# A change to a kernel

A Trainium2 kernel in raw Bass. Each change is traced through the code before it is run; then its result is given, and at the end why.

## The inputs

From the reference program:

~~~python
D_MODEL = 1024
BATCH = 1
SEQ = 512
DEPTH = 2
GRID_W = 64
CTX_LEN = 256
HEAD_DIM = 64
ROPE_THETA = 10000.0
Q_BLOCK = 128
MLA_HEADS = 8
MLA_Q_RANK = 256
MLA_KV_RANK = 128
MLA_NOPE = 64
MLA_ROPE = 32
MLA_V = 64
SWA_HEADS = 8
SWA_KV_HEADS = 2
SWA_GROUP = SWA_HEADS // SWA_KV_HEADS
WINDOW = 128
DIFF_HEADS = D_MODEL // (2 * HEAD_DIM)
D_FF = 2816
ALPHA = (2 * DEPTH) ** 0.25
BETA = (8 * DEPTH) ** -0.25
LN_EPS = 1e-5
RMS_EPS = 1e-6
NEG_INF = -1e30
N_EVEN = (DEPTH + 1) // 2
N_ODD = DEPTH // 2
EVEN_Q_SIZES = (MLA_Q_RANK, SWA_HEADS * HEAD_DIM)
EVEN_KV_SIZES = (MLA_KV_RANK, MLA_ROPE, SWA_KV_HEADS * HEAD_DIM, SWA_KV_HEADS * HEAD_DIM)
EVEN_Q_COLS = sum(EVEN_Q_SIZES)
EVEN_IN = EVEN_Q_COLS + sum(EVEN_KV_SIZES)
EVEN_OUT = MLA_HEADS * MLA_V + SWA_HEADS * HEAD_DIM
DIFF_QK_COLS = DIFF_HEADS * 2 * HEAD_DIM
ODD_IN = 3 * DIFF_QK_COLS
ODD_OUT = DIFF_HEADS * 2 * HEAD_DIM
DEPTH_2 = 1
SSM_WIDTH = D_MODEL // 2
SSM_GROUP = 16
SSM_STATE = 64
DT_MIN = 1e-3
def setup_inputs(seed=0):
    out = dict(first_inputs(seed))
    for name, value in second_inputs(seed + 1).items():
        if name != "x":
            out[name + "_2"] = value
    return out
def setup_inputs(seed=0):
    import zlib
    import numpy as np
    out = dict(_drawn_inputs(seed))
    spreads = {}
    factors = {'b_mod': 7.227,
     'ln1_g': 2.992,
     'ln1_b': 2.835,
     'ln2_g': 3.077,
     'ffn_conv_b': 8.0,
     'mla_q_norm': 8.0,
     'mla_w_qb': 5.814,
     'mla_kv_norm': 8.0,
     'swa_sink': 31.842,
     'diff_lam_q1': 8.0,
     'diff_lam_k1': 5.751,
     'diff_lam_q2': 38.0,
     'diff_lam_k2': 64.0,
     'diff_subln_g': 64.0,
     'mix_norm_g_2': 2.919,
     'ssm_lam_re_2': 200.0,
     'q_norm_g_2': 29.467,
     'k_norm_g_2': 30.691,
     'cmp_pe_2': 12.269,
     'ffn_norm_g_2': 13.573,
     'ln2_b': 4.091,
     'ssm_lam_im_2': 42.776,
     'ssm_b_re_2': 57.928,
     'ssm_b_im_2': 57.464,
     'ssm_c_re_2': 57.408,
     'ssm_c_im_2': 57.296,
     'ssm_log_dt_2': 44.368}
    for name, (base, spread) in spreads.items():
        noise = np.random.default_rng([zlib.crc32(name.encode()), seed]).standard_normal(out[name].shape)
        drawn = base * np.exp(spread * noise) if base else spread * noise
        out[name] = jnp.asarray(drawn.astype(out[name].dtype))
    for name, factor in factors.items():
        out[name] = (out[name] * factor).astype(out[name].dtype)
    return out
~~~

## The kernel

This version passes the check below. Parts that the changes do not touch are left out, as marked.

~~~python
import math
from contextlib import ExitStack
import numpy as np
import concourse.bass as bass
from concourse import mybir
F32 = mybir.dt.float32
F32R = mybir.dt.float32r
I32 = mybir.dt.int32
ALU = mybir.AluOpType
ACT = mybir.ActivationFunctionType
AX_X = mybir.AxisListType.X
P = 128
D = 1024
KD = D // P
S, L = 512, 256
T = S + L
# ... lines 17 to 19 left out
HD = 64
MLA_H, NOPE, ROPE = 8, 64, 32
MLA_D = NOPE + ROPE
SWA_H, KV_H = 8, 2
DIFF_H = 8
# ... lines 25 to 32 left out
NSA_H = 8
# ... lines 34 to 37 left out
HALF = 12
# ... lines 39 to 48 left out
    for half, ms in halves():
# ... lines 50 to 58 left out
def mod1_chunks(half, m, down=False):
    if down:
        step = HALF - 1 + m if half == 0 else None
    else:
        step = m - 1 if half == 0 else m - 1 + KD
    steps_ = MF - 1 + KD
# ... lines 65 to 75 stand in the diff
EARLY = 2 * KD
def mod_steps():
    steps, given = [], {0: EARLY, 1: 0}
    def step(where, layer, n):
# ... lines 80 to 86 left out
    for half, ms in halves():
# ... lines 88 to 100 left out
    for key in IN2:
# ... lines 102 to 116 left out
CONSTS = [("ident", 128), ("rot64", 128), ("rot32", 32), ("cos64", S), ("sin64", S),
# ... lines 118 to 120 left out
    at, out = 0, {}
# ... lines 122 to 126 left out
C_AT, C_N = columns(CONSTS)
def build(nc, io, known):
# ... lines 129 to 134 left out
    with ExitStack() as ctx:
        def sb(name, shape, dt=F32):
            return ctx.enter_context(nc.sbuf_tensor(name, shape, dt))
        X = sb("X", [P, KD, T])
# ... lines 139 to 142 left out
        Y = sb("Y", [P, Y_N])
# ... lines 144 to 147 left out
        C = sb("C", [P, C_N])
        PR = sb("PR", [P, P_N])
        MOD = sb("MOD", [P, 2, 48, 2])
        silu_c = sb("silu_c", [P, KD, 32])
        stat = sb("stat", [P, 128])
        MT = sb("MT", [P, 2, 2 * P])
        DECAY = sb("DECAY", [P, SSM_T])
        eps = sb("eps", [P, 3])
        LNC = sb("LNC", [P, 32])
        PSA = ctx.enter_context(nc.psum_tensor("PSA", [P, PS_RING, 1024], F32))
        PSF = PSA[:].rearrange("p a b -> p (a b)")
        PS = [PSA[:, i, :] for i in range(PS_RING)] + [PSF[:, 3584:4096], PSF[:, 3072:3584],
                                                       PSF[:, 512:1024], PSF[:, 1536:2048],
                                                       PSF[:, 2560:3072]]
        PAIR_T = PSF[:, 2048:3584]
        def const(name, rows=slice(0, P)):
            a, n = C_AT[name]
            return C[rows, a:a + n]
        def par(name, lo=0, n=None, rows=slice(0, P)):
            a, m = P_AT[name]
            return PR[rows, a + lo:a + lo + (m - lo if n is None else n)]
        def sem(name):
            return ctx.enter_context(nc.semaphore(name))
# ... lines 171 to 197 left out
        gate_begun = sem("gate_begun")
# ... lines 199 to 204 stand in the diff
        kcmp_squared = sem("kcmp_squared")
# ... lines 206 to 215 left out
        params_landed = sem("params_landed")
# ... lines 217 to 223 stand in the diff
        row_max = sem("row_max")
# ... lines 225 to 234 left out
        psum_filled = [sem(f"psum_filled{i}") for i in range(len(PS))]
        psum_drained = [sem(f"psum_drained{i}") for i in range(len(PS))]
        weights_landed = [sem(f"weights_landed{i}") for i in range(W_RING)]
        steps = {"act_step": 0, "dve_step": 0, "pool_step": 0, "rounded": 0, "split": 0}
        given = {}
        def one(name, key=None):
            given[name] = given.get(name, 0) + 1
            known[name, key] = given[name]
            return 1
        def value(name, key=None):
            return known.get((name, key), 1)
        def take(key, at=None):
            if at is None:
                given["jobs"] = given.get("jobs", -1) + 1
                at = given["jobs"] % PS_RING
            given["slot", at] = given.get(("slot", at), 0) + 1
            known["job", key] = (at, given["slot", at])
        def slot(key):
            return known.get(("job", key), (0, 1))[0]
        def turn(key):
            return known.get(("job", key), (0, 1))[1]
# ... lines 256 to 281 left out
        def part(buf, at, *dims):
            n = int(np.prod(dims))
            v = buf[:, at:at + n]
            if len(dims) == 1:
                return v
            names = "abcd"[:len(dims)]
            return v.rearrange(f"p ({' '.join(names)}) -> p {' '.join(names)}",
                               **dict(zip(names, dims)))
# ... lines 290 to 313 left out
        MEANS = {T: part(Y, 16896, P), S: HTMP[:, 0, S:S + P]}
        ROOTS = {T: part(Y, 17024, P), S: HTMP[:, 0, S + P:T]}
        ROOTS2, MIX_SUM = HTMP[:, 1, S:S + P], HTMP[:, 1, S + P:T]
        SQUARES = {"ln1_0": (part(Y, 10240, KD, S), part(Y, 8192, KD, L)),
# ... lines 318 to 322 left out
        for m, at, rest in ((4, 0, 7680), (5, 2048, 8192), (6, 4096, 8704), (7, 10240, 17664)):
# ... lines 324 to 330 left out
        for chunk, buf, at in ((("up", 0, 1), YS, 12288), (("gate", 0, 2), YS, 14336),
                               (("diff_in", 3), YS, 10240), (("diff_in", 4), YS, 12288),
                               (("up", 1, 1), HS, 8192), (("gate", 1, 2), HS, 10240),
                               (("in2", "u", 3), YS, 0), (("in2", "cb", 0), YS, 2048),
                               (("up", 2, 1), YS, 16384), (("gate", 2, 2), YS, 12288)):
            HOMES[chunk] = part(buf, at, 2, CHUNK)
        LN_SCALE, LN_SHIFT = (LNC[:, a:a + 16].rearrange("p (k s) -> p k s", s=2) for a in (0, 16))
# ... lines 338 to 346 left out
        GC = part(Y, 24 * T, 3, T)
# ... lines 348 to 355 stand in the diff
        CB = part(Y, 6144, 4, S)
        EC = (part(Y, 5120, 2, S), part(Y, 11264, 2, S))
        XB = (part(Y, 2048, 2, S), part(Y, 3072, 2, S))
        VB, ZB = part(Y, 18432, 2, S), part(Y, 19456, 2, S)
# ... lines 360 to 367 stand in the diff
        ETMP = part(C, spare + S, S)
        EA = MT[:].rearrange("p a b -> p (a b)").rearrange("p (c i a) -> p c i a", c=2, i=SSM_T)
        EB = silu_c[:].rearrange("p a b -> p (a b)").rearrange("p (c i a) -> p c i a", c=2, i=SSM_T)
        HID = part(Y, 15872, 2, P)
# ... lines 372 to 377 left out
        BP = {3: BB, 2: part(H32, 8192, 2, SSM_T, 32), 1: part(H32, 9216, 2, SSM_T, 32)}
# ... lines 379 to 382 left out
        NP = [part(Y, at, 1024) for at in (8192, 9216, 10240, 14848)]
        NPT = (part(Y, 11264, 1024), part(Y, 13824, 1024))
        PC = part(Y, 12288, 4, 8, 16)
        PCT = part(Y, 12800, S)
        VC = part(Y, 13312, 8, HD)
# ... lines 388 to 421 left out
        PASSES = {key: range(0 if key == "ln1_0" else 4, KD)
# ... lines 423 to 474 left out
        def nsa_width(u):
            return (u[2] + 1) * P
# ... lines 477 to 494 left out
        def _(sp):
# ... lines 496 to 507 left out
            for c in range(3, len(wplan)):
                if c == W_RING:
                    sp.dma_start(C[:], io["consts"]).then_inc(consts_landed, 16)
# ... lines 511 to 522 left out
        def _(pe):
            def mm(out, lhsT, rhs, first, last):
                return pe.matmul(out, lhsT, rhs, start=first, stop=last)
# ... lines 526 to 1076 left out
            pe.wait_ge(psum_drained[3], given["slot", 3])
# ... lines 1078 to 1113 left out
            def chunk_inputs(q):
                keys = [("bu", q, h) for h in range(2)]
# ... lines 1116 to 1121 left out
                for ri in range(2):
                    for j in range(STEP):
                        for r in range(4):
                            key, rows = keys[r // 2], slice(32 * r, 32 * r + 32)
# ... lines 1126 to 1130 left out
            def lag_kernels():
# ... lines 1132 to 1136 left out
                for later in range(2):
                    if later:
                        pe.wait_ge(observed, value("observed", 2))
                    for q in range(4):
                        for ri in range(2):
                            for r in range(4):
                                i, rows = 4 * q + r, slice(32 * r, 32 * r + 32)
# ... lines 1144 to 1168 left out
                ins.then_inc(psum_filled[slot(key)], 1)
            HIDDEN_AT = ((4, 6), (7, 8))
# ... lines 1171 to 1179 stand in the diff
                        take(key, at)
                        if turn(key) > 1:
                            pe.wait_ge(psum_drained[slot(key)], turn(key) - 1)
                chunk = ("cmp1", which, part_)
                pe.wait_ge(weights_landed[w_slot(*chunk)], w_turn(*chunk))
                w = W[:, w_slot(*chunk), :].rearrange("p (j c) -> p j c", c=256)
                for m, key in enumerate(keys):
                    for j in range(4):
                        ins = mm(PS[slot(key)][:, 0:32], w[:, j, m * P:(m + 1) * P], XKV[:, which, 4 * part_ + j, :],
                                 part_ == j == 0, part_ == j == 3)
                    if part_ == 3:
                        ins.then_inc(psum_filled[slot(key)], 1)
                if part_ < 3:
# ... lines 1193 to 1206 stand in the diff
                for m in range(2):
                    pe.wait_ge(psum_drained[slot(("hidden", 0, m))], turn(("hidden", 0, m)))
                project(("kcmp",), lambda k: wk[:, k, :], 2, lambda k, lo, n: HK[:, k, :], ((0, 32, 0),), at=7)
            def compressed_values():
                wv = W[:, w_slot("cmp2"), 256:384].rearrange("p (k c) -> p k c", k=2)
                for m in range(2):
                    pe.wait_ge(psum_drained[slot(("hidden", 1, m))], turn(("hidden", 1, m)))
                project(("vcmp",), lambda k: HID[:, k, :], 2, lambda k, lo, n: wv[:, k, :], ((0, HD, 0),), at=8)
                w_last_job(("vcmp",), "cmp2")
# ... lines 1216 to 1231 stand in the diff
            def compressed_turned():
                key = ("cmp_turned",)
                pe.wait_ge(cmp_weights, value("cmp_weights"))
                take(key, 5)
# ... lines 1236 to 1242 left out
            def values_and_gates(between):
# ... lines 1244 to 1250 left out
                for c in range(3):
# ... lines 1252 to 1266 left out
                    else:
# ... lines 1268 to 1278 stand in the diff
                if n == 3:
# ... lines 1280 to 1312 stand in the diff
                take(key, 2)
# ... lines 1314 to 1322 left out
            def nsa_output(u, n):
# ... lines 1324 to 1329 left out
                outs = [PS[slot(key)][HD * t:HD * t + HD, i * P:(i + 1) * P] for t in range(2)]
                if b == 0:
                    for t in range(2):
                        mm(outs[t], VC[:, 2 * p + t, :], PCT[:, i * P:(i + 1) * P], True, False)
                pe.wait_ge(psum_drained[slot((u, "turned"))], turn((u, "turned")))
# ... lines 1335 to 1345 stand in the diff
                if n == 1:
# ... lines 1347 to 1375 left out
        def _(act):
            def link(ins):
                n = steps["act_step"] = steps["act_step"] + 1
                ins.then_inc(act_step, 1)
                act.wait_ge(act_step, n)
            def copy_out(key, dst, rows=slice(0, P), lo=0, n=T, scale=1.0, func=ACT.Copy):
# ... lines 1382 to 1391 stand in the diff
                act.wait_ge(weights_landed[c % W_RING], 16 * (c // W_RING + 1))
# ... lines 1393 to 1404 left out
            def round_input(key, k, src, dst):
                act.wait_ge(input_made, value("input_made", (key, k)))
                act.activation(dst, src, ACT.Copy).then_inc(input_rounded, one("input_rounded", (key, k)))
            def norm_of(key):
# ... lines 1409 to 1411 left out
                def square_of(r, k):
                    lo, n, _ = ranges[r]
                    if pre:
                        tile_ = made_by(key, r, k)
                        act.wait_ge(psum_drained[slot(tile_)], turn(tile_))
                    elif k == KD - 1:
                        at = 5 if r else 4
                        act.wait_ge(psum_drained[at], turn((key, "spread", "mean", r)))
                    else:
                        act.wait_ge(centred, value("centred", (key, r, k)))
                    act.activation(SQUARES[key][r][:, k, :], X[:, k, lo:lo + n], ACT.Square)\
                        .then_inc(squared, one("squared", (key, r, k)))
# ... lines 1424 to 1428 left out
                def root_of(r):
                    q = ranges[r][1] // 4
                    act.wait_ge(psum_filled[5], turn((key, "var", r)))
                    act.activation(ROOTS[n_all][:, 0:q], PS[5][:, 256 * r:256 * r + q], ACT.Sqrt,
                                   bias=eps[:, 1:2] if pre else eps[:, 0:1]).then_inc(psum_drained[5], 1)
                    if mix:
                        act.wait_ge(mix_sums, value("mix_sums", r))
                        act.activation(ROOTS2[:, 0:q], MIX_SUM[:, 0:q], ACT.Sqrt, bias=eps[:, 2:3])\
                            .then_inc(mix_rooted, one("mix_rooted", r))
                def spread_inverse(r):
                    act.wait_ge(psum_drained[5 if r else 4], turn((key, "spread", "inverse", r)))
                def scale_and_round(r, k):
                    lo, n, s = ranges[r]
                    if k < KD and not pre:
# ... lines 1443 to 1446 left out
                        if mix:
                            act.activation(X[:, k, lo:lo + n], X[:, k, lo:lo + n], ACT.Identity,
                                           scale=par("ln2_g", 8 + k, 1), bias=par("ln2_b", 8 + k, 1))\
# ... lines 1450 to 1540 left out
            def feed_forward(f, n):
                for half, ms in halves():
# ... lines 1543 to 1546 left out
                    for m in ms:
# ... lines 1548 to 1570 left out
                        if f == 1 and m == 5:
                            act.wait_ge(angles, value("angles"))
                            act.activation(SM[:, 10, :], SM[:, 9, :], ACT.Sin)
                            act.activation(SM[:, 11, :], SM[:, 9, :], ACT.Sin, scale=0.5).then_inc(sines, one("sines"))
# ... lines 1575 to 1648 left out
            for g in range(2):
                for c in range(3):
                    more_weights(("diff_in", 16 + 4 * g + c))
                if g:
                    act.wait_ge(lambda_logs, value("lambda_logs"))
                    act.activation(stat[:, 34:36], stat[:, 32:34], ACT.Exp).then_inc(lambda_exps, one("lambda_exps"))
# ... lines 1655 to 1701 left out
            def in2(key):
# ... lines 1703 to 1707 left out
                elif what == "cc":
                    if m >= 2:
                        act.wait_ge(psum_drained[slot(("cx", m - 2))], turn(("cx", m - 2)))
                    copy_out(key, ZT[:, m % 2, :], n=S)
                elif what == "q2":
                    if m == 0:
# ... lines 1714 to 1720 stand in the diff
                ps = PS[slot(("lags",))][:, 0:S].rearrange("p (b k c) -> p k b c", b=2, c=32)
                later = X[:, :, S:T].rearrange("p k (b c) -> p k b c", c=P)
                for r in range(4):
                    rows = slice(32 * r, 32 * r + 32)
# ... lines 1725 to 1735 left out
            def hidden_keys():
                for m in range(2):
                    copy_out(("hidden", 0, m), HK[:, m, :], n=32, func=ACT.Gelu_apprx_tanh)
            def hidden_values():
                for m in range(2):
# ... lines 1741 to 1760 stand in the diff
                act.activation(KCS[:, 0:32], ps[:, 0:32], ACT.Square).then_inc(kcmp_squared, one("kcmp_squared"))
# ... lines 1762 to 1790 stand in the diff
            values_and_gates()
            for n in range(len(NSA_UNITS) + 5):
                if n == 2:
                    copy_out(("cmp_turned",), PCT, n=S)
# ... lines 1795 to 1835 left out
        def _(pool):
            def link(ins):
                n = steps["pool_step"] = steps["pool_step"] + 1
                ins.then_inc(pool_step, 1)
                pool.wait_ge(pool_step, n)
# ... lines 1841 to 1856 left out
            pool.memset(eps[:, 1:2], RMS_EPS).then_inc(constants_set, one("constants_set"))
# ... lines 1858 to 1861 left out
            pool.tensor_copy(KM[64:96, :, :], KR[64:96, :].unsqueeze(1).broadcast_to((32, MLA_H, T))).then_inc(shared_key_spread, one("shared_key_spread"))
# ... lines 1863 to 1885 left out
        def _(dve):
            def link(ins):
                n = steps["dve_step"] = steps["dve_step"] + 1
                ins.then_inc(dve_step, 1)
                dve.wait_ge(dve_step, n)
            tt, ts, stt = dve.tensor_tensor, dve.tensor_scalar, dve.scalar_tensor_tensor
            def early_sums(q):
                key = ("early", q, "sums")
                dve.wait_ge(psum_filled[slot(key)], turn(key))
                tt(MOD[:, 0, 0:16, :].rearrange("p (h c) s -> p h c s", h=2)[:, :, 2 * q:2 * q + 2, :],
                   PS[slot(key)][:, 0:8].rearrange("p (h c s) -> p h c s", h=2, c=2),
                   par("b_mod", 0, 16).rearrange("p (h c) -> p h c", h=2)[:, :, 2 * q:2 * q + 2].unsqueeze(3)
                   .broadcast_to((P, 2, 2, 2)), ALU.add).then_inc(psum_drained[slot(key)], 1)
# ... lines 1899 to 2352 left out
            for n in range(11):
# ... lines 2354 to 2371 left out
                if n == 9:
                    dve.wait_ge(psum_drained[slot(("kva_ms",))], turn(("kva_ms",)))
                    link(dve.reciprocal(RST[:, 1, :], RST[:, 1, :]))
                    stt(KVA, KVA, par("kv_norm"), RST[:, 1, :], ALU.mult, ALU.mult).then_inc(low_rank_normed, one("low_rank_normed", 1))
# ... lines 2376 to 2405 left out
            for n in range(len(units) + 6):
# ... lines 2407 to 2424 left out
                if 1 <= n <= len(units):
# ... lines 2426 to 2428 left out
                    _, s0, s1, inverse, ratio = diff_stat(n - 1)
# ... lines 2430 to 2432 left out
                    stt(p0, p1, ratio, p0, ALU.mult, ALU.add).then_inc(rows_normalised, one("rows_normalised", u))
            dve.wait_ge(head_rooted, value("head_rooted"))
            dve.reciprocal(stat[:, 96:128], stat[:, 96:128]).then_inc(head_inverted, one("head_inverted"))
# ... lines 2436 to 2455 left out
            dve.tensor_reduce(eps[:, 2:3], LN_SCALE[:, :, 1], AX_X, ALU.add)                .then_inc(mix_sums, one("mix_sums", "constant"))
            feed_forward(1, LAT)
            norm_of("ln2_1", lambda m, s: MOD[:, 1, 40 + m, s:s + 1])
            def in2(key):
# ... lines 2460 to 2465 left out
                elif what in ("kc", "vc"):
                    which = {"kc": 0, "vc": 1}[what]
                    dve.wait_ge(psum_filled[slot(key)], turn(key))
# ... lines 2469 to 2477 stand in the diff
                    dve.wait_ge(psum_drained[slot(key)], turn(key))
                    z = CX[:, m, :]
                    link(ts(CV, z, par("conv2", 8 + m, 1), None, ALU.mult))
                    link(stt(CV[:, 1:S], z[:, 0:S - 1], par("conv2", 4 + m, 1), CV[:, 1:S], ALU.mult, ALU.add))
# ... lines 2482 to 2487 left out
            def chunk_states(q):
# ... lines 2489 to 2505 left out
                for t in range(4):
                    i, cols = 4 * q + t, slice(t * CHUNKS, (t + 1) * CHUNKS)
# ... lines 2508 to 2545 left out
                dve.wait_ge(observed, value("observed", j))
# ... lines 2547 to 2565 stand in the diff
                for q in range(4):
# ... lines 2567 to 2600 stand in the diff
            mx = stat[:, 64:96]
            link(dve.tensor_reduce(mx, rows_, AX_X, ALU.max))
            link(ts(mx, mx, NEG / 10, None, ALU.max))
            tt(rows_, rows_, mx.unsqueeze(2).broadcast_to((P, 32, 16)), ALU.subtract).then_inc(cmp_shifted, one("cmp_shifted"))
            dve.wait_ge(cmp_exped, value("cmp_exped"))
# ... lines 2606 to 2612 stand in the diff
            m4 = mx.rearrange("p (i h) -> p i h", i=4)
            link(tt(m4, m4, g0, ALU.mult))
            tt(rows_, rows_, mx.unsqueeze(2).broadcast_to((P, 32, 16)), ALU.mult).then_inc(cmp_weights, one("cmp_weights"))
            for n in range(len(NSA_UNITS) + 6):
                if n in (6, 8, 10):
                    more_weights(("in2", "vg", (n - 6) // 2))
                if n < len(NSA_UNITS):
# ... lines 2620 to 2622 left out
                    both = PS[slot(key)].rearrange("p (t c) -> p t c", t=2)
# ... lines 2624 to 2627 left out
                if 2 <= n < len(NSA_UNITS) + 2:
# ... lines 2629 to 2631 left out
                    _, sums, inverse = nsa_stat(n - 2)
# ... lines 2633 to 2636 left out
                    for t in range(2):
                        rows = NP[(n - 2) % 4][:, t * S:t * S + w]
# ... lines 2639 to 2691 left out
def tiles(a):
    return a.reshape(-1, P, a.shape[-1]).transpose(1, 0, 2)
def column(v):
    return v.reshape(-1, P).T
# ... lines 2696 to 2701 stand in the diff
            return cols(i["w_mod"][key[1]], P * key[2])
# ... lines 2703 to 2721 left out
        if what in ("mix0", "mix1", "mix2", "diff_in"):
            name = {"mix0": "ab_w_out", "mix1": "diff_w_out", "mix2": "w_out_2", "diff_in": "diff_w_in"}[what]
            return cols(i[name][0], P * key[1])
        if what in ("gate", "up"):
# ... lines 2726 to 2729 left out
        if what == "down":
# ... lines 2731 to 2733 left out
            return cols(w[first:min(first + D, (HALF * P, D_FF)[half])], P * m)
        if what == "in2":
            w, name = i["w_in_2"][0], key[1]
# ... lines 2737 to 2746 stand in the diff
            return tiles(i["cmp_w1_2"][0, key[1], 512 * key[2]:512 * key[2] + 512])
        if what == "cmp2":
            wk, wv = tiles(i["cmp_w2_2"][0, 0]), tiles(i["cmp_w2_2"][0, 1])
            return np.concatenate([np.concatenate([wk, wk], 2).reshape(P, -1), wv.reshape(P, -1)], 1)
        if what == "mg":
            return cols(i["w_in_2"][0], 3352 + D * key[2] + P * key[1])
        if what == "glu":
# ... lines 2754 to 2760 stand in the diff
    for n, key in enumerate(plan):
# ... lines 2762 to 2764 left out
def pack_params(i):
    def states(v):
        return v.reshape(SSM_T, P).T
    def rows(v, n=1):
        return np.broadcast_to(v.reshape(1, -1), (P, v.size))
    cols = {
# ... lines 2771 to 2785 left out
        "kn": np.tile(i["k_norm_g_2"][0].T, (2, 1)),
# ... lines 2787 to 2790 left out
        cols[n] = np.concatenate([column(i[n][0]), column(i[n][1])], 1)
# ... lines 2792 to 2831 left out
    return np.concatenate([c[n] for n, _ in CONSTS], 1).astype(np.float32), rope32.reshape(P, -1)
# ... lines 2833 to 2846 left out
    for _ in range(2):
# ... lines 2848 to 2855 left out
~~~

## The check

Each version is built for the chip and then run in the instruction-level simulator with its race detector on. The run must end, and the outputs must be finite and agree with the reference within bounds. A version can fail by a data race, a semaphore race, a deadlock, NaN or inf, wrong values, a read of memory that it has not written, or a refusal by the build. The simulator fills memory that was never written with NaN and refuses most reads of bytes that still belong to an earlier tile.

## Change 1, to the kernel above

~~~diff
--- before.py
+++ after.py
@@ -65,11 +65,13 @@
     return range(0) if step is None or step < 0 else range(48 * step // steps_, 48 * (step + 1) // steps_)
 IN2 = ([("u", m) for m in range(4)] + [("cb", m) for m in range(4)]
        + [(w, m) for m in range(4) for w in ("cc", "cx")]
-       + [(w, g) for w in ("kc", "vc") for g in range(KV_H)] + [("q2", m) for m in range(4)]
-       + [(w, g) for g in range(KV_H) for w in ("ksel", "kwin")]
+       + [("kc", 0), ("vc", 0)] + [("q2", m) for m in (2, 3, 0, 1)] + [("ksel", 0), ("kwin", 0)]
        + [("vg", c) for c in range(3)])
-CMP_AT = [(key, ("cmp1", n // 4, n % 4)) for n, key in enumerate(IN2[18:26])] + [(("kwin", 0), ("cmp2",))]
-QK_JOBS = IN2[20:28]
+IN2_TILES = IN2[4:24]
+HIDDEN_STEP = 14
+CMP_AT = [(IN2_TILES[HIDDEN_STEP + n // 2], ("cmp1", n // 4, n % 4)) for n in range(8)] + [(("ksel", 0), ("cmp2",))]
+QK_JOBS = IN2[18:24]
+HEAD_OF = [p + 4 * t for p in range(4) for t in range(2)]
 STEP = 4
 CHUNKS = S // STEP
 TURNED_AT = {14: (3, 2), 15: (1,), 17: (0,)}
@@ -199,6 +201,8 @@
         gate_ready = sem("gate_ready")
         head_rooted = sem("head_rooted")
         head_inverted = sem("head_inverted")
+        head_inverse_ready = sem("head_inverse_ready")
+        head_columns_set = sem("head_columns_set")
         head_squared = sem("head_squared")
         input_ready = sem("input_ready")
         kcmp_normed = sem("kcmp_normed")
@@ -217,7 +221,6 @@
         phasor_parts = sem("phasor_parts")
         phasors = sem("phasors")
         pool_step = sem("pool_step")
-        qk_normed = sem("qk_normed")
         qk_squared = sem("qk_squared")
         residual_scaled = sem("residual_scaled")
         rope_done = sem("rope_done")
@@ -348,8 +351,8 @@
         U = part(H32, 8192, 4, S)
         CX = part(H32, 8192 + 2048, 4, S)
         QN = part(Y, 0, 4, S)
-        KSL = part(Y, 2048, KV_H, S)
-        KWN = part(Y, 3072, KV_H, S)
+        KSL = part(Y, 2048, S)
+        KWN = part(Y, 3072, S)
         VSL = part(Y, 4096, 4, P)
         VWN = part(Y, 4608, 4, P)
         XKV = part(Y, 5120, 2, 16, 32)
@@ -360,8 +363,9 @@
         CV = VB[:, 0, :]
         OB = part(Y, 8192, STEP - 1, 2, SSM_T, 32)
         OBJ = [OB[:, j] for j in range(STEP - 1)] + [part(Y, 0, 2, SSM_T, 32)]
-        QSQ = part(Y, 8192, 2, S)
-        QR = part(Y, 9216, 2, S)
+        QSQ = part(Y, 8192, 4, S)
+        HEAD_ROOTS = part(Y, 10240, 2, P)
+        PICK = part(Y, 20480, 64)
         ZT = part(Y, 4096, 2, S)
         spare = C_AT["cos64"][0]
         SM = part(C, spare, 32, SSM_T)
@@ -1171,9 +1175,8 @@
             def hidden(which, part_):
                 keys = [("hidden", which, m) for m in range(2)]
                 if part_ == 0:
-                    for g in range(2):
-                        key = (("kc", "vc")[which], g)
-                        pe.wait_ge(psum_drained[slot(key)], turn(key))
+                    key = (("kc", "vc")[which], 0)
+                    pe.wait_ge(psum_drained[slot(key)], turn(key))
                     for h in range(2):
                         pe.wait_ge(psum_drained[slot(("bu", 3, h))], turn(("bu", 3, h)))
                     for key, at in zip(keys, HIDDEN_AT[which]):
@@ -1193,14 +1196,38 @@
                     ins.then_inc(weights_used, last_use(*chunk))
                 else:
                     w_last_job(keys[1], *chunk)
-            def norm_sums(j, at=None):
-                key = QK_JOBS[j] + ("ms",)
-                pe.wait_ge(qk_squared, value("qk_squared", QK_JOBS[j]))
+            def norm_sums(key, jobs, at):
                 take(key, at)
                 if turn(key) > 1:
                     pe.wait_ge(psum_drained[slot(key)], turn(key) - 1)
-                mm(PS[slot(key)][:, 0:S], const("m64"), QSQ[:, j % 2, :], True, True)\
-                    .then_inc(psum_filled[slot(key)], 1)
+                pe.wait_ge(head_columns_set, value("head_columns_set"))
+                for j in jobs:
+                    pe.wait_ge(qk_squared, value("qk_squared", QK_JOBS[j]))
+                for q in range(4):
+                    for g, j in enumerate(jobs):
+                        ins = mm(PS[slot(key)][32 * g:32 * g + 32, 0:P], PICK[:, 30 - 2 * q:62 - 2 * q],
+                                 QSQ[:, j % 4, q * P:(q + 1) * P], q == 0, q == 3)
+                ins.then_inc(psum_filled[slot(key)], 1)
+            def norm_spread(which, jobs, ats):
+                pe.wait_ge(head_inverse_ready, value("head_inverse_ready", which))
+                for at in ats:
+                    key = ("inverse", which, at)
+                    take(key, at)
+                    if turn(key) > 1:
+                        pe.wait_ge(psum_drained[at], turn(key) - 1)
+                for a, at in enumerate(ats):
+                    if a:
+                        pe.wait_ge(psum_drained[slot(("k_ms",))], turn(("k_ms",)))
+                    for q in range(4):
+                        for g in (2 * a, 2 * a + 1):
+                            rows = slice(32 * g, 32 * g + 32)
+                            out = PS[at][:, (g % 2) * S + q * P:(g % 2) * S + q * P + P]
+                            for h in range(2):
+                                c = 32 * g + 2 * q + h
+                                ins = mm(out[HD * h:HD * h + HD, :],
+                                         const("ident", rows)[:, c:c + 1].broadcast_to((32, HD)),
+                                         HEAD_ROOTS[rows, which, :], True, True)
+                    ins.then_inc(psum_filled[at], 1)
             def compressed_keys():
                 pe.wait_ge(weights_landed[w_slot("cmp2")], w_turn("cmp2"))
                 wk = W[:, w_slot("cmp2"), 0:256].rearrange("p (k c) -> p k c", k=2)
@@ -1216,16 +1243,15 @@
             def compressed_scores():
                 pe.wait_ge(kcmp_normed, value("kcmp_normed"))
                 key = ("cmp_scores",)
-                pe.wait_ge(psum_drained[slot(("kwin", 0, "ms"))], turn(("kwin", 0, "ms")))
-                take(key, 0)
+                take(key, 1)
                 if turn(key) > 1:
                     pe.wait_ge(psum_drained[slot(key)], turn(key) - 1)
                 ps = PS[slot(key)]
                 for h in range(NSA_H):
-                    r = slice(HD * (h % 2), HD * (h % 2) + HD)
-                    g = h // 4
+                    g = h % 2
+                    r = slice(HD * g, HD * g + HD)
                     for i in range(4):
-                        at = (h % 2) * S + (i * 4 + h // 2) * 16
+                        at = g * S + (i * 4 + h // 2) * 16
                         ins = mm(ps[:, at:at + 16],
                                  QN[r, h // 2, i * P:(i + 1) * P], KC[r, g * 16:(g + 1) * 16], True, True)
                 ins.then_inc(psum_filled[slot(key)], 1)
@@ -1268,11 +1294,13 @@
                         w_last_job(("vg_out", 1), *chunk)
             def between_values(c):
                 if c == 0:
-                    norm_sums(6, 7)
-                    norm_sums(7, 1)
+                    norm_sums(("k_ms",), (4, 5), 7)
+                    norm_spread(0, range(4), (0, 1))
+                else:
+                    norm_spread(1, (4, 5), (0,))
                     compressed_scores()
             chunk_inputs(0)
-            for n, key in enumerate(IN2[4:28]):
+            for n, key in enumerate(IN2_TILES):
                 tile(key, ("in2",) + key, HS2, LAT)
                 if n % 4 == 3 and n < 12:
                     chunk_inputs(n // 4 + 1)
@@ -1280,33 +1308,32 @@
                     lag_kernels()
                 if n % 4 == 0 and 4 <= n <= 16:
                     read_out(n // 4 - 1)
-                if 14 <= n < 22:
-                    hidden((n - 14) // 4, (n - 14) % 4)
-                if n >= 18:
-                    norm_sums(n - 18, 6 if n % 2 else 4)
-                if n == 22:
+                if HIDDEN_STEP <= n < HIDDEN_STEP + 4:
+                    for step in (2 * (n - HIDDEN_STEP), 2 * (n - HIDDEN_STEP) + 1):
+                        hidden(step // 4, step % 4)
+                if n == 19:
+                    norm_sums(("q_ms",), range(4), 6)
+                if n == 18:
                     compressed_keys()
                     compressed_values()
             pe.wait_ge(kcmp_squared, value("kcmp_squared"))
             project(("kcmp_ms",), lambda k: const("m64"), 1, lambda k, lo, n: KCS[:, 0:32], ((0, 32, 0),), at=7)
-            for at in range(4):
-                pe.wait_ge(psum_drained[at], given["slot", at])
             given["jobs"] = 4 * (given["jobs"] // 4) + 3
-            for key in (("ksel", 0, "ms"), ("vcmp",)):
-                pe.wait_ge(psum_drained[slot(key)], turn(key))
+            pe.wait_ge(psum_drained[slot(("vcmp",))], turn(("vcmp",)))
             values_and_gates(between_values)
             def nsa_scores(u, n):
                 _, p, i, b = u
                 key = (u, "scores")
-                if n in (1, 16):
-                    pe.wait_ge(qk_normed, value("qk_normed", ("kwin", p // 2)))
+                if n < 2:
+                    keys = ("inverse", 1, 0)
+                    pe.wait_ge(psum_drained[slot(keys)], turn(keys))
                 take(key, n % 2)
                 if turn(key) > 1:
                     pe.wait_ge(psum_drained[slot(key)], turn(key) - 1)
                 for t in range(2):
                     r = slice(HD * t, HD * t + HD)
                     ins = mm(PS[slot(key)][:, t * S:t * S + nsa_width(u)], QN[r, p, i * P:(i + 1) * P],
-                             (KSL, KWN)[b][r, p // 2, 0:nsa_width(u)], True, True)
+                             (KSL, KWN)[b][r, 0:nsa_width(u)], True, True)
                 ins.then_inc(psum_filled[slot(key)], 1)
             def nsa_turn(u, n):
                 key, i = (u, "turned"), u[2]
@@ -1335,11 +1362,10 @@
                 for c in range(i + 1):
                     for t in range(2):
                         at = (t * (i + 1) + c) * P
-                        ins = mm(outs[t], (VSL, VWN)[b][:, c, (p // 2) * HD:(p // 2 + 1) * HD],
+                        ins = mm(outs[t], (VSL, VWN)[b][:, c, t * HD:(t + 1) * HD],
                                  NPT[n % 2][:, at:at + P], False, b == 1 and c == i)
                 if i == 3 and b:
                     ins.then_inc(psum_filled[slot(key)], 1)
-            pe.wait_ge(psum_drained[slot(("ksel", 1, "ms"))], turn(("ksel", 1, "ms")))
             for n in range(len(NSA_UNITS) + 4):
                 if n < len(NSA_UNITS):
                     nsa_scores(NSA_UNITS[n], n)
@@ -1382,10 +1408,10 @@
                 act.wait_ge(psum_filled[slot(key)], turn(key))
                 ps = PS[slot(key)]
                 act.activation(dst, ps[rows, lo:lo + n], func, scale=scale).then_inc(psum_drained[slot(key)], 1)
-            def root(key, dst, n, which, scale=1.0):
+            def root(key, dst, n, which, scale=1.0, rows=slice(0, P)):
                 act.wait_ge(psum_filled[slot(key)], turn(key))
                 ps = PS[slot(key)]
-                act.activation(dst, ps[:, 0:n], ACT.Sqrt, bias=eps[:, which:which + 1],
+                act.activation(dst, ps[rows, 0:n], ACT.Sqrt, bias=eps[rows, which:which + 1],
                                scale=scale).then_inc(psum_drained[slot(key)], 1)
             def round_weights(n):
                 c = w_index[splits[n]]
@@ -1714,7 +1740,7 @@
                         act.wait_ge(psum_filled[slot(("y", 3))], turn(("y", 3)))
                     copy_out(key, QN[:, m, :], n=S)
                 elif what in ("ksel", "kwin"):
-                    copy_out(key, {"ksel": KSL, "kwin": KWN}[what][:, m, :], n=S)
+                    copy_out(key, {"ksel": KSL, "kwin": KWN}[what], n=S)
                 more_weights(("in2",) + key)
             def keep_kernels():
                 act.wait_ge(psum_filled[slot(("lags",))], turn(("lags",)))
@@ -1741,20 +1767,16 @@
                     key = ("hidden", 1, m)
                     act.wait_ge(psum_filled[slot(key)], turn(key))
                     src = PS[slot(key)][:, 0:32].rearrange("p (g c) -> p g c", g=2)
+                    dst = HID[:, m, :].rearrange("p (h g c) -> p h g c", g=2, c=16)
                     for g in range(2):
-                        dst = HID[:, m, 64 * g:64 * g + 64].rearrange("p (h c) -> p h c", c=16)
-                        ins = act.activation(dst, src[:, g, :].unsqueeze(1).broadcast_to((P, 4, 16)),
+                        ins = act.activation(dst[:, :, g, :], src[:, g, :].unsqueeze(1).broadcast_to((P, 4, 16)),
                                              ACT.Gelu_apprx_tanh)
                     ins.then_inc(psum_drained[slot(key)], 1)
             def square_of(j):
                 what, m = QK_JOBS[j]
                 act.wait_ge(psum_drained[slot((what, m))], turn((what, m)))
-                act.activation(QSQ[:, j % 2, :], {"q2": QN, "ksel": KSL, "kwin": KWN}[what][:, m, :],
+                act.activation(QSQ[:, j % 4, :], QN[:, m, :] if what == "q2" else {"ksel": KSL, "kwin": KWN}[what],
                                ACT.Square).then_inc(qk_squared, one("qk_squared", QK_JOBS[j]))
-            def root_of(j):
-                if j >= 2:
-                    act.wait_ge(qk_normed, value("qk_normed", QK_JOBS[j - 2]))
-                root(QK_JOBS[j] + ("ms",), QR[:, j % 2, :], S, 1)
             def keep_compressed():
                 act.wait_ge(psum_filled[slot(("kcmp",))], turn(("kcmp",)))
                 ps = PS[slot(("kcmp",))]
@@ -1762,29 +1784,28 @@
                 copy_out(("kcmp",), KC, n=32)
             for key in IN2[:4]:
                 in2(key)
-            for n, key in enumerate(IN2[4:28]):
+            for n, key in enumerate(IN2_TILES):
+                if n == 16:
+                    hidden_keys()
                 if n == 18:
-                    hidden_keys()
-                    square_of(0)
-                    square_of(1)
-                if n >= 19:
-                    root_of(n - 19)
-                    square_of(n - 17)
-                if n == 22:
                     hidden_values()
-                if n == 23:
+                if n == 19:
                     keep_compressed()
                 in2(key)
+                if n == 16:
+                    square_of(0)
+                if 16 <= n < 19:
+                    square_of(n - 15)
                 if n == 3:
                     keep_kernels()
                 if n % 4 == 0 and 4 <= n <= 16:
                     q = n // 4 - 1
                     copy_out(("y", q), U[:, q, :], n=S, func=ACT.Gelu_apprx_tanh)
+            root(("q_ms",), HEAD_ROOTS[:, 0, :], P, 1)
+            square_of(4)
+            square_of(5)
             root(("kcmp_ms",), KCS[:, 32:64], 32, 1)
-            root_of(5)
-            square_of(7)
-            root_of(6)
-            root_of(7)
+            root(("k_ms",), HEAD_ROOTS[0:64, 1, :], P, 1, rows=slice(0, 64))
             act.wait_ge(cmp_shifted, value("cmp_shifted"))
             flat = PC[:].rearrange("p a b c -> p (a b c)")
             act.activation(flat, flat, ACT.Exp).then_inc(cmp_exped, one("cmp_exped"))
@@ -2469,9 +2490,11 @@
                     ps = PS[slot(key)]
                     for half in range(2):
                         rows = slice(64 * half, 64 * half + 64)
-                        src = ps[rows, 0:S].rearrange("p (b j s) -> p j b s", b=16, s=2)[:, :, :, half]
                         pe_ = par("pe", 16 * which, 16, rows).unsqueeze(2).broadcast_to((64, 16, 16))
-                        ins = tt(XKV[rows, which, :, 16 * m:16 * m + 16], src, pe_, ALU.add)
+                        for g in range(2):
+                            of = slice(64 * g, 64 * g + 64)
+                            src = ps[of, 0:S].rearrange("p (b j s) -> p j b s", b=16, s=2)[:, :, :, half]
+                            ins = tt(XKV[rows, which, :, 16 * g:16 * g + 16], src, pe_, ALU.add)
                     ins.then_inc(psum_drained[slot(key)], 1)
                 more_weights(("in2",) + key)
                 if what == "cx":
@@ -2547,19 +2570,22 @@
             def spread_values():
                 dve.wait_ge(psum_filled[slot(("vcmp",))], turn(("vcmp",)))
                 ps = PS[slot(("vcmp",))]
-                for h in range(NSA_H):
-                    a, _ = C_AT["head_rows"]
-                    ins = ts(VC[:, h, :], ps[:, 0:HD], C[:, a + h:a + h + 1], None, ALU.mult)
-                ins.then_inc(psum_drained[slot(("vcmp",))], 1)
+                tt(VC, ps[:, 0:HD].unsqueeze(1).broadcast_to((P, NSA_H, HD)),
+                   const("head_rows").unsqueeze(2).broadcast_to((P, NSA_H, HD)), ALU.mult)\
+                    .then_inc(psum_drained[slot(("vcmp",))], 1)
             def norm_heads(j):
                 what, m = QK_JOBS[j]
-                buf, gain = {"q2": (QN, stat[:, 38:39]), "ksel": (KSL, par("kn", 1, 1)),
+                buf, gain = {"q2": (QN[:, m, :], stat[:, 38:39]), "ksel": (KSL, par("kn", 1, 1)),
                              "kwin": (KWN, par("kn", 2, 1))}[what]
-                dve.wait_ge(psum_drained[slot((what, m, "ms"))], turn((what, m, "ms")))
-                r = QR[:, j % 2, :]
-                link(dve.reciprocal(r, r))
-                stt(buf[:, m, :], buf[:, m, :], gain, r, ALU.mult, ALU.mult)\
-                    .then_inc(qk_normed, one("qk_normed", QK_JOBS[j]))
+                key = ("inverse", j // 4, j % 4 // 2)
+                dve.wait_ge(psum_filled[slot(key)], turn(key))
+                ins = stt(buf, buf, gain, PS[slot(key)][:, (j % 2) * S:(j % 2 + 1) * S], ALU.mult, ALU.mult)
+                if j % 2:
+                    ins.then_inc(psum_drained[slot(key)], 1)
+            def invert_roots(which):
+                key, roots = ((("q_ms",), HEAD_ROOTS[:, 0, :]), (("k_ms",), HEAD_ROOTS[0:64, 1, :]))[which]
+                dve.wait_ge(psum_drained[slot(key)], turn(key))
+                dve.reciprocal(roots, roots).then_inc(head_inverse_ready, one("head_inverse_ready", which))
             link(ts(stat[:, 38:39], par("qn"), HD ** -0.5, None, ALU.mult))
             def add_skip():
                 dve.wait_ge(psum_drained[slot(("lags",))], turn(("lags",)))
@@ -2567,34 +2593,36 @@
                     ins = stt(lag_kernel(0, q), const("ident"), par("ssm_d", q, 1), lag_kernel(0, q),
                               ALU.mult, ALU.add)
                 ins.then_inc(kernels_ready, one("kernels_ready"))
-            for n, key in enumerate(IN2[4:28]):
+            for n, key in enumerate(IN2_TILES):
                 if n % 4 == 0 and n < 16:
                     chunk_states(n // 4)
                 if n < STEP:
                     observe(n)
                 if n in (6, 10):
                     chunk_phasors(n // 4 + 1)
-                if n == 23:
+                if n == 19:
                     spread_values()
-                if n >= 19:
-                    norm_heads(n - 19)
+                if n == 16:
+                    link(dve.memset(PICK, 0.0))
+                    dve.memset(PICK[0:HD, 30:31], 1.0 / HD)
+                    dve.memset(PICK[HD:P, 31:32], 1.0 / HD).then_inc(head_columns_set, one("head_columns_set"))
                 in2(key)
                 if n == 3:
                     add_skip()
+            invert_roots(0)
             dve.wait_ge(psum_drained[slot(("kcmp_ms",))], turn(("kcmp_ms",)))
             link(dve.reciprocal(KCS[:, 32:64], KCS[:, 32:64]))
             stt(KC, KC, par("kn", 0, 1), KCS[:, 32:64], ALU.mult, ALU.mult).then_inc(kcmp_normed, one("kcmp_normed"))
-            norm_heads(5)
-            norm_heads(6)
+            invert_roots(1)
+            for j in range(6):
+                norm_heads(j)
             dve.wait_ge(psum_filled[slot(("cmp_scores",))], turn(("cmp_scores",)))
             ps = PS[slot(("cmp_scores",))]
             mask = const("cmp_mask").rearrange("p (a c) -> p a c", a=4)
-            for i in range(4):
-                for odd in range(2):
-                    at = odd * S + 64 * i
-                    ins = tt(PC[:, i].rearrange("p (h o) c -> p h o c", o=2)[:, :, odd, :],
-                             ps[:, at:at + 64].rearrange("p (h c) -> p h c", c=16),
-                             mask[:, i, :].unsqueeze(1).broadcast_to((P, 4, 16)), ALU.add)
+            for odd in range(2):
+                ins = tt(PC[:, :, odd::2, :],
+                         ps[:, odd * S:odd * S + 256].rearrange("p (i h c) -> p i h c", i=4, c=16),
+                         mask.unsqueeze(2).broadcast_to((P, 4, 4, 16)), ALU.add)
             ins.then_inc(psum_drained[slot(("cmp_scores",))], 1)
             dve.wait_ge(psum_drained[slot(("cmp_scores",))], turn(("cmp_scores",)))
             rows_ = PC[:].rearrange("p a b c -> p (a b) c")
@@ -2606,7 +2634,6 @@
             link(dve.tensor_reduce(mx, rows_, AX_X, ALU.add))
             link(ts(mx, mx, 1e-30, None, ALU.max))
             link(dve.reciprocal(mx, mx))
-            norm_heads(7)
             for j in range(2):
                 dve.wait_ge(psum_drained[slot(("vg_out", j))], turn(("vg_out", j)))
             g0 = GT[:].rearrange("p i (h b) -> p i h b", b=3)[:, :, :, 0]
@@ -2696,6 +2723,8 @@
 def pack_weights(i):
     def cols(w, at, n=P):
         return tiles(w[:, at:at + n])
+    def by_pair(w, n):
+        return np.concatenate([w[:, n * h:n * h + n] for h in HEAD_OF], 1)
     def one(key):
         what = key[0]
         if what == "mod":
@@ -2737,10 +2766,11 @@
             at = {"u": 0, "cb": 512, "cc": 1024, "cx": 1536, "q2": 2048, "kc": 2560, "vc": 2688,
                   "ksel": 2816, "kwin": 3072, "vg": 0}[name]
             if name in ("kc", "vc", "ksel", "kwin"):
-                at += 64 * key[2]
-                return tiles(np.concatenate([w[:, at:at + 64]] * 2, 1))
+                return cols(w, at)
+            if name == "q2":
+                return cols(by_pair(w[:, 2048:2560], HD), P * key[2])
             if name == "vg":
-                both = tiles(np.concatenate([w[:, 2944:3072], w[:, 3200:3328], w[:, 3328:3352]], 1))
+                both = tiles(np.concatenate([w[:, 2944:3072], w[:, 3200:3328], by_pair(w[:, 3328:3352], 3)], 1))
                 return both[:, 3 * key[2]:3 * key[2] + 3]
             return cols(w, at + P * key[2])
         if what == "cmp1":
@@ -2754,7 +2784,8 @@
             glu = i["ssm_w_glu_2"][0]
             return np.concatenate([cols(glu, P * key[1]), cols(glu, D + P * key[1])], 1)
         if what == "ycy":
-            return np.concatenate([cols(i["conv_w_out_2"][0], P * key[1]), cols(i["nsa_w_o_2"][0], P * key[1])], 1)
+            heads = by_pair(i["nsa_w_o_2"][0].T, HD).T
+            return np.concatenate([cols(i["conv_w_out_2"][0], P * key[1]), cols(heads, P * key[1])], 1)
         raise KeyError(key)
     plan = plan_weights()
     out = np.zeros((len(plan), P, CHUNK), np.float32)
~~~

### Trace

1. Hunks in diff order.
 - IN2 drops the duplicated k/v tiles. `IN2_TILES = IN2[4:24]` has 20 keys: n=0-3 cb, 4-11 cc/cx, 12 kc, 13 vc, 14-17 q2 (2,3,0,1), 18 ksel, 19 kwin. CMP_AT puts two cmp1 chunks after each of tiles 14-17. QK_JOBS has 6 entries.
 - Semaphores: two added, `qk_normed` removed.
 - Y views: KSL/KWN halve, QSQ is 8192-10240, HEAD_ROOTS 10240-10496, PICK 20480-20544.
 - PE: hidden, norm_sums, norm_spread, compressed_scores (slot 1), between_values, tile loop, removed drain waits, nsa_scores, nsa_output.
 - ACT: root gains rows, copies, HID order, squares, loop.
 - DVE: XKV, VC, norm_heads, invert_roots, PICK memsets, loop, mask add.
 - Host: by_pair for q2, gates and w_o.

2. PSUM map. PS[0..3] are bank pairs (0,1), (2,3), (4,5), (6,7). PS[4]=bank 7, PS[5]=6, PS[6]=1, PS[7]=3, PS[8]=5. A tile of S columns fills only the first bank of its slot.

3. XKV at n=12: `src = ps[of, 0:S]` starts at partition 64g, while `pe_` and the output start at 64·half. Is that legal? in0 is PSUM and in1 is SBUF; the Trainium skill's Vector engine page restricts only two SBUF inputs that start in different quadrants. For g=1, half=0, psum rows 64-127 hold head 1's even tokens and go to XKV rows 0-63, columns 16:32, as the second tile did before. The last of four ops increments the drain. `hidden` waits on that drain for its single key.

4. hidden: n=14 runs (0,0),(0,1); n=15 (0,2),(0,3); n=16 (1,0),(1,1); n=17 (1,2),(1,3). CMP_AT gives the same chunk order. The planner lines that consume CMP_AT, where a key now repeats, are left out, as are the rounding lookahead and ring size. ACT drains hidden 0 at the head of n=16 and hidden 1 at the head of n=18. PE filled these at n=15 and n=17, so no cycle. At n=18 kcmp goes to PS[7] and vcmp to PS[8], both freed by `hidden_values`. ACT's keep_compressed and DVE's spread_values at n=19 wait on PE work issued after tile 18.

5. Is QN overwritten early? OBJ[3] covers Y 0-1024, meaning QN m=0,1. Tiles 14 and 15 write m=2,3 (1024-2048), clear of it. At n=16, m=0 reaches the wait for `("y", 3)` filled; PE issues read_out(3) right after tile 16. KSL and KWN come later at n=18, 19 over XB, after that wait. QSQ and HEAD_ROOTS lie over OB (8192-11264); square_of(0) follows `in2(key)` at n=16, so the same wait covers them.

6. PICK: Y must reach 20736 because `GC = part(Y, 24 * T, 3, T)` does, so 20544 fits. `link(dve.memset(PICK, 0.0))` precedes the two column writes, and the last increments head_columns_set, which PE waits for. For q=3 the slice is 24:56, inside 64. Column 30 lands at c=2q and 31 at 2q+1, so row 32g+2q+h receives the mean of head half h for token block q. Remaining rows add zero.

7. Does interleaving four groups in bank 1 lose sums? Each g writes its own quadrant, 32g to 32g+32, with `q == 0` as start. The PSUM page says that groups in different quadrants of a bank are independent, so every start clears only its own. For k_ms only rows 0:64 are written, and root reads `rows=slice(0, 64)`. Idle rows give sqrt(eps), whose inverse is finite.

8. Squares: ACT makes 0 and 1 at n=16, 2 at n=17, 3 at n=18; all four q2 copies precede their square. PE's q_ms at n=19 waits for them. Jobs 4,5 reuse QSQ 0,1: `root(("q_ms",), ...)` first waits for q_ms filled, so PE has finished reading.

9. norm_spread(0): for g=3, q=3, h=1, c=103; ident row 103 is in rows 96:128, so the product copies HEAD_ROOTS row 103 to 64 output rows. The stationary operand broadcasts one column with step 0 over SBUF, at row start 96 and output start 64. Do different row tiles meet in one bank? g=0 uses bank 0, g=1 bank 1, g=2 bank 2, g=3 bank 3, so each bank sees one row tile. Bank 3 holds k_ms until `if a: pe.wait_ge(psum_drained[slot(("k_ms",))]`. Bank 1's q_ms was drained before DVE's invert_roots(0). Banks 0 and 2 are covered by the take waits.

10. Tail order. PE: kcmp_ms, values c=0, k_ms, spread 0; then spread 1, scores. ACT: q_ms root, squares 4,5, kcmp_ms root, k_ms root. DVE: invert 0, kc norm, invert 1, heads 0-5, scores. invert 1 needs the k_ms root, which PE filled before spread 0. Spread 1 needs head 1's drain; DVE reaches it after spread 0's first fill. No loop. A third call of between_values would repeat spread 1 and leave it undrained. The call is unprinted; the `else:` holding `w_last_job(("vg_out", 1), *chunk)` fits only calls at c=0 and 1, but does not prove it.

11. compressed_scores takes slot 1, whose preceding drain is head 3's, so all of QN is normalised. kcmp_normed covers KC. Row tiles g go to bank 2+g. Nsa units 0 and 1 wait for inverse (1,0), drained by head 5, so KSL and KWN are final. NP[2] overwrites HEAD_ROOTS, but DVE has seen spread 1 filled.

12. The removed `for at in range(4)` waits. Slots 0 and 1 get take waits. Slots 2 and 3 are used by vg jobs whose take lines are left out. Bank 5's vcmp wait stays. Bank 7's last user is now hidden (0,0), awaited in compressed_keys. Nothing printed shows an unguarded write.

13. Head order. Position 2p+t is head p+4t, group t. q2 columns, gates and w_o rows are all permuted by HEAD_OF. KC uses g=h%2. HID is `(h g c)`, so 16-row block 2h+g matches head_rows. Values take `t * HD`. Plain `cols(w, at)` puts group t on rows 64t. All agree.

14. Mask add: PC[:, :, odd::2, :] is [P,4,4,16], three free dims, as early_sums already uses. PSUM is i-major then pair then c, matching `(i * 4 + h // 2) * 16`. VC's product has one PSUM input and an 8-wide mask; the width of head_rows is left out, though columns a to a+7 were read before.

15. Weighing: no printed line yields a fault. The residual doubts are the unseen rounding lookahead with doubled cmp1 chunks, the removed waits, and other users of QN 2,3. The riskiest new access is spread 0's write into bank 3 over k_ms, closed by the k_ms drain wait. The version is expected to pass.

Verdict before the run: it passes the check (chance of passing: 73 in 100).

### Result

The version passed the check. It also gave the right result on a Trainium2 chip.

## Why change 1 passed

A near version failed with a data race:

~~~text
PsumBankConflict: PSUM bank conflict (core 0): Activation READ(PSA) and the earlier PE WRITE(PSA) both use PSUM bank 3, partitions 0-31, and nothing orders them: the earlier instruction is PE instruction #11476 and engine Activation is only synchronized with PE instructions through #11469.
Prior Instruction I-14175 :  PE Matmult out=[dt.float32@PSA_set+1536:[[4096, 64], [1, 128]]] in=[dt.float32@Y_set+2000896:[[20736, 32], [1, 128]], dt.float32@C_set+182208:[[1897, 32], [0, 64]]] start_tensor_calc=True stop_tensor_calc=True tile_size=(32, 64) tile_position=(96, 0) 
[cut]
~~~

From that version to this one:

~~~diff
--- before.py
+++ after.py
@@ -1216,13 +1216,17 @@
                     if turn(key) > 1:
                         pe.wait_ge(psum_drained[at], turn(key) - 1)
-                for q in range(4):
-                    for g, j in enumerate(jobs):
-                        rows, out = slice(32 * g, 32 * g + 32), PS[ats[g // 2]][:, (g % 2) * S + q * P:(g % 2) * S + q * P + P]
-                        for h in range(2):
-                            c = 32 * g + 2 * q + h
-                            ins = mm(out[HD * h:HD * h + HD, :], const("ident", rows)[:, c:c + 1].broadcast_to((32, HD)),
-                                     HEAD_ROOTS[rows, which, :], True, True)
-                            if q == 3 and h == 1 and g % 2 == 1:
-                                ins.then_inc(psum_filled[ats[g // 2]], 1)
+                for a, at in enumerate(ats):
+                    if a:
+                        pe.wait_ge(psum_drained[slot(("k_ms",))], turn(("k_ms",)))
+                    for q in range(4):
+                        for g in (2 * a, 2 * a + 1):
+                            rows = slice(32 * g, 32 * g + 32)
+                            out = PS[at][:, (g % 2) * S + q * P:(g % 2) * S + q * P + P]
+                            for h in range(2):
+                                c = 32 * g + 2 * q + h
+                                ins = mm(out[HD * h:HD * h + HD, :],
+                                         const("ident", rows)[:, c:c + 1].broadcast_to((32, HD)),
+                                         HEAD_ROOTS[rows, which, :], True, True)
+                    ins.then_inc(psum_filled[at], 1)
             def compressed_keys():
                 pe.wait_ge(weights_landed[w_slot("cmp2")], w_turn("cmp2"))
~~~

The easiest place to break is bank 3. It is the second half of `PS[1]`, and also `PS[7]` (`PSF[:, 1536:2048]`), where `norm_sums(("k_ms",), (4, 5), 7)` puts the key sums. ACT reads those through `root(("k_ms",), HEAD_ROOTS[0:64, 1, :], ...)`. For spread 0 the `take` waits in `norm_spread` count drains of slots 0 and 1 that ACT makes before its k_ms root, so they do not cover that read of slot 7.

In the near version no k_ms wait stood before the writes. Its message names a PE matmult at `PSA_set+1536`, `tile_position=(96, 0)`: that is g=3, q=0, h=0. The other access is an ACT read of bank 3, partitions 0-31. The message does not print the ACT instruction; it is very likely the k_ms root, since that is what the added wait covers.

The passing version does the pair for `PS[0]` first, then holds at `pe.wait_ge(psum_drained[slot(("k_ms",))], turn(("k_ms",)))` before any write to `PS[1]`. ACT's root increments that semaphore. There is no cycle, because k_ms is filled before the spread and its root does not need the spread.

The deciding rule is in the message and in the skill's PSUM page: two engines must be ordered per bank and quadrant, whatever view names the bytes.

The trace in hindsight. The forecast was right. Step 9 decided it: it placed g=3 in bank 3, saw that k_ms lives there, and quoted the wait that the near version lacked. Step 10 showed that the wait adds no loop. Steps 4, 10, 12 and 14 leaned on left-out lines: the rounding lookahead, how often `between_values` is called, the takes for the value tiles, and the width of head_rows. The pass settles all four for the simulator; the chip run gave the right result too.

To carry over. When PSUM slots are overlapping views of one tensor, map every new write to its 2 KiB bank and quadrant and find what orders it after the drain of each other view using that bank and quadrant (a wait on that drain, or one that implies it), since a per-slot turn count does not by itself cover an alias.
